# A change to a kernel

A Trainium2 kernel in Tile for eight cores. Each change is traced through the code before it is run; then its result is given, and at the end why.

## The inputs

From the reference program:

~~~python
D_MODEL = 2048
BATCH = 1
SEQ = 256
DEPTH = 1
PLE_DIM = 256
ATTN_HEADS = 8
ATTN_HEAD_DIM = 128
ATTN_BLOCK = 128
MLSTM_HEADS = 4
MLSTM_QK_DIM = 128
MLSTM_V_DIM = 256
MLSTM_CHUNK = 64
CONV_WIDTH = 4
ATTN_WIDTH = ATTN_HEADS * ATTN_HEAD_DIM
MLSTM_QK_WIDTH = MLSTM_HEADS * MLSTM_QK_DIM
MLSTM_WIDTH = MLSTM_HEADS * MLSTM_V_DIM
MIX_WIDTH = ATTN_WIDTH + MLSTM_WIDTH
D_FF = -(-8 * D_MODEL // (3 * 256)) * 256
IN_WIDTHS = (ATTN_WIDTH, ATTN_WIDTH, ATTN_WIDTH, ATTN_HEADS,
             MLSTM_QK_WIDTH, MLSTM_QK_WIDTH, MLSTM_WIDTH, MLSTM_HEADS, MLSTM_HEADS, MLSTM_WIDTH)
IN_COLS = sum(IN_WIDTHS)
EPS = 1e-6
kernel_name = 'fox_mlstm_parallel_hybrid_block'
_first_inputs = setup_float32
_narrow_inputs = setup_float32
~~~

The reference program's inputs, by name, type and shape, before any split over the cores:

~~~text
x: bfloat16 [1, 256, 2048]
p: bfloat16 [1, 1, 256, 256]
w_norm_mix: bfloat16 [1, 2048]
w_in: bfloat16 [1, 2048, 6160]
fox_f_bias: bfloat16 [1, 8]
q_norm_w: bfloat16 [1, 128]
k_norm_w: bfloat16 [1, 128]
mlstm_conv_w: bfloat16 [1, 4, 1024]
mlstm_conv_b: bfloat16 [1, 1024]
mlstm_i_bias: bfloat16 [1, 4]
mlstm_f_bias: bfloat16 [1, 4]
mlstm_out_norm_w: bfloat16 [1, 1024]
w_out: bfloat16 [1, 2048, 2048]
w_norm_ffn: bfloat16 [1, 2048]
w_ffn_gate: bfloat16 [1, 2048, 5632]
w_ffn_up: bfloat16 [1, 2048, 5632]
w_ffn_down: bfloat16 [1, 5632, 2048]
w_norm_ple: bfloat16 [1, 2048]
w_ple_gate: bfloat16 [1, 2048, 2048]
w_ple_proj: bfloat16 [1, 256, 2048]
w_ple_post_norm: bfloat16 [1, 2048]
~~~

## The kernel

This version passes the check below.

~~~python
import concourse.bass as bass
from concourse import mybir
from concourse.replica_groups import get_hbm_peer
BF = mybir.dt.bfloat16
F32 = mybir.dt.float32
ALU = mybir.AluOpType
ACTF = mybir.ActivationFunctionType
AX = mybir.AxisListType
GROUPS = [list(range(8))]
EPS = 1e-6
QS = 128 ** -0.5
BIG = 1e30
D = 2048
NFF = 704
def input_shard_spec():
    c = ("core_a", "core_b", "hbm")
    q = ("hbm", "core_a", "core_b")
    pair = ("core_a", "core_b")
    return {
        "x": (None, None, "hbm"),
        "w_norm_mix": (None, "hbm"),
        "w_in": (None, "hbm", None),
        "fox_f_bias": (None, c),
        "mlstm_i_bias": (None, pair),
        "mlstm_f_bias": (None, pair),
        "mlstm_out_norm_w": (None, c),
        "w_out": (None, None, q),
        "w_norm_ffn": (None, q),
        "w_ffn_gate": (None, None, c),
        "w_ffn_up": (None, None, c),
        "w_ffn_down": (None, c, None),
        "w_norm_ple": (None, q),
        "w_ple_gate": (None, None, q),
        "w_ple_proj": (None, None, q),
        "w_ple_post_norm": (None, q),
    }
class InOrder:
    def __init__(self, tc, eng):
        self.tc, self.eng, self.last = tc, eng, None
    def __getattr__(self, name):
        fn = getattr(self.eng, name)
        def call(*a, **k):
            one = fn(*a, **k)
            ins = getattr(one, "ins", None)
            if ins is not None:
                if self.last is not None:
                    self.tc.add_manual_dep(ins, self.last, mybir.DependencyInfo(mybir.DependencyClass.NoSync,
                                                                                mybir.DependencyReason.DATA))
                self.last = ins.name
            return one
        return call
def kernel(tc, ins, outs):
    nc = tc.nc
    out = outs[0][0]
    V, A, PE, GP, SP = nc.vector, nc.scalar, nc.tensor, nc.gpsimd, nc.sync
    with tc.sbuf_pool(name="sb", bufs=1) as sb, tc.sbuf_pool(name="wk", bufs=2) as wk, tc.sbuf_pool(name="ov", bufs=1) as ov, \
            tc.psum_pool(name="ps", bufs=6) as ps, tc.psum_pool(name="pt", bufs=2) as pt:
        def T(name, shape, dt=F32):
            return sb.tile(shape, dt, name=name)
        def O(name, kb, shape, dt=F32):
            return ov.tile(shape, dt, name=name, offset=int(kb * 1024))
        def P(name, shape=(128, 512), dt=F32):
            return ps.tile(list(shape), dt, name=name, tag="acc")
        def PT(name, shape, dt=BF):
            return pt.tile(list(shape), dt, name=name, tag="tp")
        mm = PE.matmul
        tsl = [slice(0, 128), slice(128, 256)]
        rvg = T("rvg", [128, 8])
        rvq = [T(f"rvq{t}", [128, 2, 1, 128]) for t in range(2)]
        rvm = [T(f"rvm{t}", [128, 2, 128]) for t in range(2)]
        rvv = [T(f"rvv{t}", [128, 2, 1, 128]) for t in range(2)]
        rvo = [T(f"rvo{t}", [128, 1, 128]) for t in range(2)]
        m1 = [T(f"m1{h}", [128, 258], BF) for h in range(2)]
        e1 = [T(f"e1{h}", [128, 8, 258], BF) for h in range(2)]
        m2 = [T(f"m2{h}", [128, 260], BF) for h in range(2)]
        e2 = [T(f"e2{h}", [128, 8, 260], BF) for h in range(2)]
        m3 = [T(f"m3{h}", [128, 8, 256], BF) for h in range(2)]
        e3 = [T(f"e3{h}", [128, 8, 256], BF) for h in range(2)]
        m4 = [T(f"m4{h}", [128, 258], BF) for h in range(2)]
        m5 = [T(f"m5{h}", [128, 256], BF) for h in range(2)]
        shared = [rvg[:]] + [r[:] for r in rvq + rvm + rvv + rvo + e1 + e2 + e3]
        with tc.collective(replica_groups=GROUPS, shared_outs=shared, sems=19) as cc:
            body(tc, ins, out, T, O, P, PT, wk, cc, rvg, rvq, rvm, rvv, rvo, m1, e1, m2, e2, m3, e3, m4, m5)
def body(tc, ins, out, T, O, P, PT, wk, cc, rvg, rvq, rvm, rvv, rvo, m1, e1, m2, e2, m3, e3, m4, m5):
    nc = tc.nc
    GP, SP = nc.gpsimd, nc.sync
    V, A, PE = (InOrder(tc, e) for e in (nc.vector, nc.scalar, nc.tensor))
    mm = PE.matmul
    tsl = [slice(0, 128), slice(128, 256)]
    def swap(i, dst, src):
        for arm in tc.SwitchCoreId([mybir.EngineType.Pool]):
            pr = get_hbm_peer(arm.pa)
            cc.remote_dma(dst, src, remote_sem=cc.sems[i], pid=pr.peer_pid, routing_id=pr.peer_routing_id,
                          dma_engine_mask=pr.peer_dma_mask)
        cc.wait_inc(cc.sems[i], 16, acquire=[dst], expected_ns=1500)
    hist = []
    NOSYNC = mybir.DependencyInfo(mybir.DependencyClass.NoSync, mybir.DependencyReason.DATA)
    SYNC = mybir.DependencyInfo(mybir.DependencyClass.Sync, mybir.DependencyReason.DATA)
    def bulk(dst, src, after=None, depth=3):
        one = SP.dma_start(out=dst, in_=src)
        if hist:
            tc.add_manual_dep(one.ins, hist[-1], NOSYNC)
        if len(hist) >= depth:
            tc.add_manual_dep(one.ins, hist[-depth], SYNC)
        if after is not None:
            tc.add_manual_dep(one.ins, after, SYNC)
        hist.append(one.ins.name)
    xsrc = ins["x"][0].rearrange("(t p) d -> p t d", p=128)
    x = O("x", 24, [128, 2, 1024], BF)
    prm = T("prm", [8, 128], BF)
    bias = T("bias", [128, 3], BF)
    prm2 = T("prm2", [13, 128], BF)
    A.dma_start(out=prm[:], in_=ins["w_norm_mix"][0].rearrange("(k p) -> k p", p=128))
    for t in range(2):
        SP.dma_start(out=x[:, t, :], in_=xsrc[:, t, :])
    pid = SP.partition_id()
    j2 = pid // 2
    bA = (nc.scalar.partition_id() + 1) % 2
    pidV = nc.vector.partition_id()
    bV, jV = pidV % 2, pidV // 2
    nc.scalar.preload_act_table_set("natural_log_exp_and_others")
    wsrc = ins["w_in"][0].rearrange("(k p) c -> p k c", p=128)
    wb = {}
    woff = {"aq": 0, "ak": 4, "mq": 8, "mk": 10, "mv": 12, "av": 16, "mo": 20}
    wg = T("wg", [128, 8, 4], BF)
    for nm, off, n in (("aq", j2 * 256, 256), ("ak", j2 * 256 + 1024, 256), ("mq", j2 * 128 + 3080, 128),
                       ("mk", j2 * 128 + 3592, 128), ("mv", j2 * 256 + 4104, 256), ("av", j2 * 256 + 2048, 256),
                       ("mo", j2 * 256 + 5136, 256)):
        wb[nm] = O("w_" + nm, woff[nm], [128, 8, n], BF)
        bulk(wb[nm][:], wsrc[:, :, bass.ds(off, n)])
        if nm == "aq":
            for i, goff in enumerate((pid + 3072, j2 + 5132, j2 + 5128, j2 * 2 + (pid + 1) % 2 + 3072)):
                SP.dma_start(out=wg[:, :, i:i + 1], in_=wsrc[:, :, bass.ds(goff, 1)])
    pin = T("pin", [128, 2, 256], BF)
    bulk(pin[:], ins["p"][0, 0].rearrange("(t p) d -> p t d", p=128))
    wpp = T("wpp", [128, 2, 256], BF)
    bulk(wpp[:], ins["w_ple_proj"][0].rearrange("(k p) c -> p k c", p=128))
    wo = T("wo", [128, 16, 256], BF)
    wosrc = ins["w_out"][0].rearrange("(k p) c -> p k c", p=128)
    for i in range(2):
        bulk(wo[:, 8 * i:8 * i + 8, :], wosrc[:, 8 * i:8 * i + 8, :])
    rows = T("rows", [128, 3, 256], BF)
    for i, nm in enumerate(("w_norm_ffn", "w_norm_ple", "w_ple_post_norm")):
        bulk(rows[:, i, :], ins[nm][0:1, :].partition_broadcast(128))
    gsrc = ins["w_ffn_gate"][0].rearrange("(k p) c -> p k c", p=128)
    usrc = ins["w_ffn_up"][0].rearrange("(k p) c -> p k c", p=128)
    wgu = []
    for c0, n in ((0, 256), (256, 256), (512, 192)):
        wgu.append(T(f"wgu{len(wgu)}", [128, 16, 2, n], BF))
    def load_gu(i, k, **how):
        c0, n = ((0, 256), (256, 256), (512, 192))[i]
        bulk(wgu[i][:, k:k + 8, 0, :], gsrc[:, k:k + 8, c0:c0 + n], **how)
        bulk(wgu[i][:, k:k + 8, 1, :], usrc[:, k:k + 8, c0:c0 + n])
    load_gu(0, 0)
    ident = T("ident", [128, 128])
    GP.memset(ident[:], 1.0)
    GP.affine_select(ident[:], ident[:], pattern=[[-1, 128]], compare_op=ALU.is_equal, fill=0.0, base=0,
                     channel_multiplier=1)
    identb = T("identb", [128, 128], BF)
    V.tensor_copy(identb[:], ident[:])
    ones = T("ones", [128, 128])
    V.memset(ones[:], 1.0)
    onesb = T("onesb", [128, 128], BF)
    V.memset(onesb[:], 1.0 / 128)
    onecb = T("onecb", [128, 1], BF)
    V.memset(onecb[:], 1.0)
    zrow = T("zrow", [128, 128])
    V.memset(zrow[:], 0.0)
    nhalf = T("nhalf", [128, 8])
    V.memset(nhalf[:], -0.5)
    pidG = GP.partition_id()
    hdG = (pidG // 2) * 128
    GP.dma_start(out=bias[:, 0:1], in_=ins["fox_f_bias"][0:1, 0:1].partition_broadcast(128))
    GP.dma_start(out=bias[:, 1:2], in_=ins["mlstm_f_bias"][0:1, 0:1].partition_broadcast(128))
    GP.dma_start(out=bias[:, 2:3], in_=ins["mlstm_i_bias"][0:1, 0:1].partition_broadcast(128))
    uext = T("uext", [128, 256])
    nuext = T("nuext", [128, 256])
    GP.memset(uext[:], 1.0)
    GP.affine_select(uext[:, 0:128], uext[:, 0:128], pattern=[[1, 128]], compare_op=ALU.is_ge, fill=0.0, base=0,
                     channel_multiplier=-1)
    for s_ in range(2):
        GP.dma_start(out=prm2[3 + 4 * s_:7 + 4 * s_, :], in_=ins["mlstm_conv_w"][0][:, bass.ds(hdG + 512 * s_, 128)])
        GP.dma_start(out=prm2[11 + s_:12 + s_, :], in_=ins["mlstm_conv_b"][0:1, bass.ds(hdG + 512 * s_, 128)])
    GP.dma_start(out=prm2[0:1, :], in_=ins["q_norm_w"][0:1, :])
    GP.dma_start(out=prm2[1:2, :], in_=ins["k_norm_w"][0:1, :])
    GP.dma_start(out=prm2[2:3, :], in_=ins["mlstm_out_norm_w"][0:1, :])
    maskp = T("maskp", [128, 128])
    GP.memset(maskp[:], 0.0)
    GP.affine_select(maskp[:], maskp[:], pattern=[[1, 128]], compare_op=ALU.is_ge, fill=BIG, base=0,
                     channel_multiplier=-1)
    maskb = T("maskb", [128, 128], BF)
    GP.memset(maskb[:], 0.0)
    GP.affine_select(maskb[:], maskb[:], pattern=[[-1, 128]], compare_op=ALU.is_ge, fill=-BIG, base=0,
                     channel_multiplier=1)
    up = T("up", [128, 2, 259], BF)
    GP.memset(up[:], 0.0)
    wu = P("wu")
    for i in range(28):
        mm(wu[:, 0:128], identb[:], identb[:], start=True, stop=True)
    prp = PT("prp", [128, 33])
    PE.transpose(prp[:, 0:8], prm[0:8, :], identb[0:8, 0:8])
    wcol = T("wcol", [128, 8])
    V.tensor_copy(wcol[:], prp[:, 0:8])
    ssx = T("ssx", [128, 2])
    V.scalar_tensor_tensor(m3[0][:, 0:4, :].rearrange("p a b -> p (a b)"), x[:, 0, :], 1.0, x[:, 0, :], ALU.mult, ALU.mult, accum_out=ssx[:, 0:1])
    xhi = O("xhi", 28, [128, 8, 256], BF)
    xlo = O("xlo", 32, [128, 8, 256], BF)
    for i in range(2):
        tp = PT("xt", [128, 4, 256])
        for t in range(2):
            for k in range(4):
                kk = 4 * i + k
                PE.transpose(tp[:, k, tsl[t]], x[:, t, kk * 128:(kk + 1) * 128], identb[:])
        for k in range(4):
            kk = 4 * i + k
            A.activation(xhi[:, kk, :], tp[:, k, :], ACTF.Copy, scale=wcol[:, kk:kk + 1])
        for k in range(4):
            kk = 4 * i + k
            V.scalar_tensor_tensor(xlo[:, kk, :], tp[:, k, :], wcol[:, kk:kk + 1], xhi[:, kk, :], ALU.mult,
                                   ALU.subtract)
    A.activation(m3[1][:, 0:4, :].rearrange("p a b -> p (a b)"), x[:, 1, :], ACTF.Square, accum_out=ssx[:, 1:2])
    V.tensor_scalar(nuext[:], uext[:], -1.0, None, op0=ALU.mult)
    sg = T("sg", [128, 2, 4])
    gpd = {}
    def proj_gates():
        gp = P("gp")
        for xx in (xhi, xlo):
            for t in range(2):
                for k in range(8):
                    mm(gp[:, 4 * t:4 * t + 4], xx[:, k, tsl[t]], wg[:, k, :], start=(t == 0 and xx is xhi and k == 0),
                       stop=(t == 1 and xx is xlo and k == 7))
        gpv = gpd[0] = gp[:, 0:8].rearrange("p (t c) -> p t c", t=2)
        V.tensor_copy(sg[:, :, 0:1], gpv[:, :, 3:4])
        V.tensor_copy(sg[:, :, 1:3], gpv[:, :, 1:3])
        V.tensor_copy(sg[:, :, 3:4], ssx[:].rearrange("p (t c) -> p t c", c=1))
        swap(0, rvg[:], sg[:].rearrange("p t c -> p (t c)"))
    psq, psm, psv, pso = {}, {}, {}, {}
    def proj_qk(t, i):
        nm = ("aq", "ak")[i]
        if i == 0:
            psq[t] = P("p_qk", [128, 2, 2, 128])
        p_ = psq[t]
        for xx in (xhi, xlo):
            for h in range(2):
                for k in range(8):
                    mm(p_[:, i, h, :], wb[nm][:, k, h * 128:(h + 1) * 128], xx[:, k, tsl[t]],
                       start=(i == 0 and h == 0 and xx is xhi and k == 0), stop=(i == 1 and h == 1 and xx is xlo and k == 7))
        if i == 1:
            s_ = wk.tile([128, 2, 1, 128], F32, name="sq_")
            A.copy(s_[:], p_[:, :, bass.ds(bA, 1), :])
            swap(1 + 4 * t, rvq[t][:], s_[:])
    def proj_mqk(t):
        p_ = psm[t] = P("p_mqk", [128, 2, 128])
        for i, nm in enumerate(("mq", "mk")):
            for k in range(8):
                mm(p_[:, i, :], wb[nm][:, k, :], xhi[:, k, tsl[t]], start=(k == 0), stop=(k == 7))
        s_ = wk.tile([128, 2, 128], F32, name="sm_")
        A.copy(s_[:], p_[:])
        swap(2 + 4 * t, rvm[t][:], s_[:])
    def proj_v(t):
        p_ = psv[t] = P("p_v", [128, 2, 2, 128])
        for i, nm in enumerate(("mv", "av")):
            for k in range(8):
                mm(p_[:, i, :, :].rearrange("p h c -> p (h c)"), xhi[:, k, tsl[t]], wb[nm][:, k, :], start=(k == 0), stop=(k == 7))
        s_ = wk.tile([128, 2, 1, 128], F32, name="sv_")
        A.copy(s_[:], p_[:, :, bass.ds(bA, 1), :])
        swap(3 + 4 * t, rvv[t][:], s_[:])
    def proj_o(t):
        p_ = pso[t] = P("p_o", [128, 2, 128])
        for h in range(2):
            for k in range(8):
                mm(p_[:, h, :], wb["mo"][:, k, h * 128:(h + 1) * 128], xhi[:, k, tsl[t]], start=(k == 0), stop=(k == 7))
        s_ = wk.tile([128, 1, 128], F32, name="so_")
        A.copy(s_[:], p_[:, bass.ds(bA, 1), :])
        swap(4 + 4 * t, rvo[t][:], s_[:])
    pc = T("pc", [128, 13])
    wqs = T("wqs", [128, 1])
    hcb = T("hcb", [128, 2])
    dg = T("dg", [128, 8, 128], BF)
    def params():
        prp2 = PT("prp2", [128, 33])
        PE.transpose(prp2[:, 0:13], prm2[:], identb[0:13, 0:13])
        V.tensor_copy(pc[:], prp2[:, 0:13])
        V.tensor_scalar(wqs[:], pc[:, 0:1], QS, None, op0=ALU.mult)
        V.tensor_scalar(hcb[:], pc[:, 11:13], -1.0, None, op0=ALU.mult)
        for j in range(8):
            V.tensor_scalar(dg[:, j, :], identb[:], pc[:, 3 + j:4 + j], None, op0=ALU.mult)
    msx = T("msx", [128, 2])
    emsx = T("emsx", [128, 2])
    rstd = T("rstd", [128, 2])
    gt = T("gt", [128, 2, 3])
    lf = T("lf", [128, 2, 2])
    dgr = T("dgr", [128, 2, 128])
    dge = T("dge", [128, 2, 128])
    def gates():
        rv = rvg[:].rearrange("p (t c) -> p t c", t=2)
        V.tensor_tensor(msx[:].rearrange("p (t c) -> p t c", c=1), ssx[:].rearrange("p (t c) -> p t c", c=1), rv[:, :, 3:4], ALU.add)
        V.tensor_scalar(msx[:], msx[:], 1.0 / D, EPS, op0=ALU.mult, op1=ALU.add)
        lnx = T("lnx", [128, 2])
        A.activation(lnx[:], msx[:], ACTF.Ln)
        A.activation(rstd[:], lnx[:], ACTF.Exp, scale=-0.5)
        gs_ = T("gsum", [128, 2, 3])
        V.tensor_tensor(gs_[:], gpd[0][:, :, 0:3], rv[:, :, 0:3], ALU.add)
        V.tensor_scalar(emsx[:], msx[:], EPS, None, op0=ALU.mult)
        for t in range(2):
            V.scalar_tensor_tensor(gt[:, t, :], gs_[:, t, :], rstd[:, t:t + 1], bias[:], ALU.mult, ALU.add)
        gab = T("gab", [128, 2, 2])
        A.activation(gab[:], gt[:, :, 0:2], ACTF.Abs)
        gex = T("gex", [128, 2, 2])
        A.activation(gex[:], gab[:], ACTF.Exp, scale=-1.0)
        gln = T("gln", [128, 2, 2])
        A.activation(gln[:], gex[:], ACTF.Ln, bias=1.0)
        for t in range(2):
            V.tensor_scalar(dgr[:, t, :], ident[:], rstd[:, t:t + 1], None, op0=ALU.mult)
            V.tensor_scalar(dge[:, t, :], ident[:], emsx[:, t:t + 1], None, op0=ALU.mult)
        V.scalar_tensor_tensor(lf[:], gt[:, :, 0:2], 0.0, gln[:], ALU.min, ALU.subtract)
    def bc(ap):
        return ap.to_broadcast([128, 128])
    rrow = T("rrow", [128, 256])
    acol = T("acol", [128, 2])
    mrow = T("mrow", [128, 256])
    enm = T("enm", [128, 256])
    wt = [T("wt0", [128, 1, 128]), T("wt1", [128, 2, 128])]
    def rowscale():
        rrp = P("rrp")
        for t in range(2):
            mm(rrp[:, tsl[t]], ones[:], dgr[:, t, :], start=True, stop=True)
        V.tensor_copy(rrow[:], rrp[:, 0:256])
    def mgates(t):
        ap_ = P("arp")
        f_ = lambda s: bc(lf[:, s, 1:2])
        a, fr = ap_[:, 0:128], ap_[:, 128:256]
        if t == 0:
            mm(a, f_(0), nuext[:, 0:128], start=True, stop=False)
            mm(a, bc(gt[:, 0, 2:3]), ident[:], start=False, stop=True)
            mm(fr, f_(0), uext[:, 0:128], start=True, stop=True)
            mm(ap_[:, 256:257], uext[:, 0:128], lf[:, 0, 1:2], start=True, stop=True)
        else:
            mm(a, f_(0), nuext[:, 128:256], start=True, stop=False)
            mm(a, f_(1), nuext[:, 0:128], start=False, stop=False)
            mm(a, bc(gt[:, 1, 2:3]), ident[:], start=False, stop=True)
            mm(fr, f_(0), uext[:, 128:256], start=True, stop=False)
            mm(fr, f_(1), uext[:, 0:128], start=False, stop=True)
            mm(ap_[:, 256:257], ones[:], lf[:, 0, 1:2], start=True, stop=False)
            mm(ap_[:, 256:257], uext[:, 0:128], lf[:, 1, 1:2], start=False, stop=True)
        V.tensor_tensor(acol[:, t:t + 1], gt[:, t, 2:3], ap_[:, 256:257], ALU.subtract)
        mr = mrow[:, tsl[t]]
        V.tensor_tensor_scan(mr, a, zrow[:], 0.0 if t == 0 else mrow[:, 127:128], ALU.max, ALU.max)
        V.tensor_tensor(enm[:, tsl[t]], fr, mr, ALU.add)
        A.activation(enm[:, tsl[t]], enm[:, tsl[t]], ACTF.Exp, scale=-1.0)
        if t == 1:
            A.activation(wt[1][:, 0, :], mr, ACTF.Exp, scale=-1.0, bias=acol[:, 0:1])
        V.tensor_tensor(wt[t][:, t, :], mr, maskp[:], ALU.add)
        A.activation(wt[t][:, t, :], wt[t][:, t, :], ACTF.Exp, scale=-1.0, bias=acol[:, t:t + 1])
    def put_stat(m, c, s_):
        V.tensor_copy(m[:, c:c + 1], s_)
        V.tensor_tensor(m[:, c + 1:c + 2], s_, m[:, c:c + 1], ALU.subtract)
    qk = T("qk", [128, 2, 256])
    def qk_norm(t):
        qr = wk.tile([128, 2, 128], F32, name="qr")
        V.tensor_tensor(qr[:].rearrange("p i (o c) -> p i o c", o=1), psq[t][:, :, bass.ds(bV, 1), :], rvq[t][:], ALU.add)
        sq = wk.tile([128, 2, 128], BF, name="sq")
        A.activation(sq[:], qr[:], ACTF.Square)
        qp = P("qp", [128, 2, 128])
        for i in range(2):
            mm(qp[:, i, :], ones[:], dge[:, t, :], start=True, stop=False)
            mm(qp[:, i, :], onesb[:], sq[:, i, :], start=False, stop=True)
        rq = wk.tile([128, 2, 128], F32, name="rq")
        A.activation(rq[:], qp[:], ACTF.Ln)
        A.activation(rq[:], rq[:], ACTF.Exp, scale=-0.5)
        for i in range(2):
            V.scalar_tensor_tensor(qk[:, i, tsl[t]], qr[:, i, :], wqs[:] if i == 0 else pc[:, 1:2], rq[:, i, :],
                                   ALU.mult, ALU.mult)
    vm = T("vm", [128, 2, 128])
    va = T("va", [128, 2, 128], BF)
    def v_sum(t):
        vs = wk.tile([128, 2, 128], F32, name="vs")
        V.tensor_tensor(vs[:].rearrange("p i (o c) -> p i o c", o=1), psv[t][:, :, bass.ds(bV, 1), :], rvv[t][:], ALU.add)
        A.activation(vm[:, t, :], vs[:, 0, :], ACTF.Copy, scale=rstd[:, t:t + 1])
        A.activation(va[:, t, :], vs[:, 1, :], ACTF.Copy, scale=rstd[:, t:t + 1])
    atn = {}
    def attn_logits(t):
        n = 128 * (t + 1)
        lp = P("lp")
        mm(lp[:, 0:n], bc(lf[:, 0, 0:1]), nuext[:, 0:n], start=True, stop=False)
        if t == 1:
            mm(lp[:, 128:256], bc(lf[:, 1, 0:1]), nuext[:, 0:128], start=False, stop=False)
        mm(lp[:, t * 128:n], identb[:], maskb[:], start=False, stop=False)
        mm(lp[:, 0:n], qk[:, 0, tsl[t]], qk[:, 1, 0:n], start=False, stop=True)
        nmx = wk.tile([128, 1], F32, name="nmx")
        V.tensor_reduce(nmx[:], lp[:, 0:n], axis=AX.X, op=ALU.max, negate=True)
        pr = wk.tile([128, 256], F32, name="pr")
        rs = wk.tile([128, 1], F32, name="rs")
        A.activation(pr[:, 0:n], lp[:, 0:n], ACTF.Exp, bias=nmx[:], accum_out=rs[:])
        V.reciprocal(rs[:], rs[:])
        pb = wk.tile([128, 256], BF, name="pb")
        V.tensor_scalar(pb[:, 0:n], pr[:, 0:n], rs[:], None, op0=ALU.mult)
        atn[t] = pb
    def attn_pt(t):
        pb = atn[t]
        ptt = PT("ptt", [128, 2, 128])
        for s in range(t + 1):
            PE.transpose(ptt[:, s, :], pb[:, s * 128:(s + 1) * 128], identb[:])
        pbt = wk.tile([128, 2, 128], BF, name="pbt")
        V.tensor_copy(pbt[:, 0:t + 1, :], ptt[:, 0:t + 1, :])
        atn[t] = pbt
    def attn_pv(t):
        pbt = atn[t]
        op = P("op")
        for s in range(t + 1):
            mm(op[:, 0:128], va[:, s, :], pbt[:, s, :], start=(s == 0), stop=(s == t))
        A.copy(m1[t][:, 0:128], op[:, 0:128])
    mqk = T("mqk", [128, 2, 256], BF)
    st = [T("st0", [128, 1, 128]), T("st1", [128, 2, 128])]
    hm = T("hm", [128, 256])
    def conv(t):
        us = wk.tile([128, 2, 128], F32, name="us")
        V.tensor_tensor(us[:], psm[t][:], rvm[t][:], ALU.add)
        V.tensor_tensor(up[:, :, 3 + 128 * t:131 + 128 * t], us[:], rrow[:, tsl[t]].rearrange("p (o c) -> p o c", o=1).to_broadcast([128, 2, 128]), ALU.mult)
        zp = P("zp", [128, 2, 128])
        for i in range(2):
            for j in range(4):
                mm(zp[:, i, :], dg[:, 4 * i + j, :], up[:, i, j + 128 * t:j + 128 * t + 128], start=(j == 0), stop=(j == 3))
        th = wk.tile([128, 2, 128], F32, name="th")
        for i in range(2):
            A.activation(th[:, i, :], zp[:, i, :], ACTF.Exp, scale=-1.0, bias=hcb[:, i:i + 1])
        V.tensor_scalar(th[:], th[:], 1e18, None, op0=ALU.min)
        A.activation(th[:], th[:], ACTF.Ln, bias=1.0)
        A.activation(th[:], th[:], ACTF.Exp, scale=-1.0)
        for i in range(2):
            V.scalar_tensor_tensor(mqk[:, i, tsl[t]], zp[:, i, :], pc[:, 11 + i:12 + i], th[:, i, :], ALU.add, ALU.mult)
    def scores(t):
        sp = P("sp", [128, 2, 128])
        for s in range(t + 1):
            mm(sp[:, s, :], mqk[:, 1, tsl[s]], mqk[:, 0, tsl[t]], start=True, stop=True)
        V.scalar_tensor_tensor(st[t][:], sp[:, 0:t + 1, :], QS, wt[t][:], ALU.mult, ALU.mult)
    def numden(t):
        nd = P("nd", [128, 2, 128])
        for s in range(t + 1):
            mm(nd[:, 0, :], ones[:], st[t][:, s, :], start=(s == 0), stop=(s == t))
        for s in range(t + 1):
            mm(nd[:, 1, :], vm[:, s, :], st[t][:, s, :], start=(s == 0), stop=(s == t))
        hden = wk.tile([128, 128], F32, name="hden")
        V.tensor_tensor(hden[:], nd[:, 0, :], enm[:, tsl[t]], ALU.max)
        V.scalar_tensor_tensor(hden[:], nd[:, 0, :], -1.0, hden[:], ALU.mult, ALU.max)
        V.reciprocal(hden[:], hden[:])
        V.tensor_tensor(hm[:, tsl[t]], nd[:, 1, :], hden[:], ALU.mult)
        hsq = wk.tile([128, 128], BF, name="hsq")
        A.activation(hsq[:], hm[:, tsl[t]], ACTF.Square)
        return hsq
    def ogate(t):
        mog = wk.tile([128, 128], F32, name="mog")
        V.tensor_tensor(mog[:].rearrange("p (o c) -> p o c", o=1), pso[t][:, bass.ds(bV, 1), :], rvo[t][:], ALU.add)
        V.tensor_tensor(mog[:], mog[:], rrow[:, tsl[t]], ALU.mult)
        A.activation(mog[:], mog[:], ACTF.Exp, scale=-1.0)
        V.tensor_scalar(mog[:], mog[:], 1e18, None, op0=ALU.min)
        A.activation(mog[:], mog[:], ACTF.Ln, bias=1.0)
        A.activation(mog[:], mog[:], ACTF.Exp, scale=-1.0)
        return mog
    def mout(t, hsq, mog):
        ssp = P("ssp")
        mm(ssp[:, 0:1], hsq[:], onecb[:], start=True, stop=True)
        V.scalar_tensor_tensor(m1[t][:, 128:256], hm[:, tsl[t]], pc[:, 2:3], mog[:], ALU.mult, ALU.mult)
        put_stat(m1[t], 256, ssp[:, 0:1])
    er = T("er", [128, 2, 256])
    xs = T("xs", [128, 2, 256], BF)
    def ebranch():
        V.tensor_copy(xs[:], x[:, :, bass.ds(jV * 256, 256)])
        ptp = PT("ptp", [128, 2, 256])
        for t in range(2):
            for k in range(2):
                PE.transpose(ptp[:, k, tsl[t]], pin[:, t, k * 128:(k + 1) * 128], identb[:])
        pT = T("pT", [128, 2, 256], BF)
        A.copy(pT[:], ptp[:])
        for t in range(2):
            ep = P("ep")
            for k in range(2):
                mm(ep[:, 0:256], pT[:, k, tsl[t]], wpp[:, k, :], start=(k == 0), stop=(k == 1))
            A.copy(er[:, t, :], ep[:, 0:256])
            junk2 = wk.tile([128, 256], F32, name="junk2", tag="junk")
            ess = wk.tile([128, 1], F32, name="ess")
            A.activation(junk2[:], er[:, t, :], ACTF.Square, accum_out=ess[:])
            put_stat(m2[t], 258, ess[:])
    def bcast(i, dst, src):
        cc.remote_dma_broadcast_einops(dst, src[:], remote_sem=cc.sems[9 + i], repeat="R p f -> S p R f")
        cc.wait_inc(cc.sems[9 + i], 16, acquire=[dst])
    def a2a(i, dst, src):
        n_ = cc.remote_dma_broadcast_einops(dst[:], src[:], remote_sem=cc.sems[9 + i], rearrange="R p S f -> S p R f")
        cc.wait_inc(cc.sems[9 + i], n_, acquire=[dst[:]])
    def kslot(e, k):
        kb = k // 2
        return e[:, (kb % 4) * 2 + kb // 4, (k % 2) * 128:(k % 2) * 128 + 128]
    def qblk(r):
        return (r % 2) * 4 + r // 2
    def stat(name, ap, cnt, n_, act_=False):
        r = T(name, [128, n_])
        V.tensor_scalar(r[:], ap, 1.0 / cnt, EPS, op0=ALU.mult, op1=ALU.add)
        if act_:
            A.activation(r[:], r[:], ACTF.Ln)
            A.activation(r[:], r[:], ACTF.Exp, scale=-0.5)
        else:
            GP.tensor_tensor(r[:], r[:], nhalf[:, 0:n_], ALU.pow)
        return r
    x2 = T("x2", [128, 2, 256])
    ew = T("ew", [128, 2, 256])
    rb = T("rb", [128, 2, 128])
    def half_out(h):
        e = e1[h]
        mst = wk.tile([128, 4], F32, name="mst")
        one = nc.vector.tensor_reduce(mst[:], e[:, :, 256:258].rearrange("p (j t) x -> p j t x", t=2), axis=AX.XY, op=ALU.add)
        tc.add_manual_dep(one.ins, V.last, NOSYNC)
        V.last = one.ins.name
        rm = stat(f"rm{h}", mst[:], 256, 4, h == 0)
        pa = P("pa")
        for r in range(8):
            mm(pa[:, 0:256], e[:, r, 0:128], wo[:, r, :], start=(r == 0), stop=(r == 7))
        V.tensor_tensor(x2[:, h, :], pa[:, 0:256], xs[:, h, :], ALU.add)
        for j in range(4):
            pj = P("pj")
            for i in range(2):
                r = 2 * j + i
                mm(pj[:, 0:256], e[:, r, 128:256], wo[:, 8 + r, :], start=(i == 0), stop=(i == 1))
            V.scalar_tensor_tensor(x2[:, h, :], pj[:, 0:256], rm[:, j:j + 1], x2[:, h, :], ALU.mult, ALU.add)
        return one.ins.name
    def send_x2(h):
        send_norm(x2[:, h, :], rows[:, 0, :], m2[h])
        bcast(2 + h, e2[h][:], m2[h])
    def send_norm(src, wrow, m):
        xw = wk.tile([128, 256], BF, name="xw")
        V.tensor_tensor(xw[:], src, wrow, ALU.mult)
        junk3 = wk.tile([128, 256], F32, name="junk3", tag="junk")
        ss = wk.tile([128, 1], F32, name="ss")
        A.activation(junk3[:], src, ACTF.Square, accum_out=ss[:])
        tp = PT("tp2", [128, 256])
        for i in range(2):
            PE.transpose(tp[:, i * 128:(i + 1) * 128], xw[:, i * 128:(i + 1) * 128], identb[:])
        V.tensor_copy(m[:, 0:256], tp[:])
        put_stat(m, 256, ss[:])
    def rowstat(name, e):
        s = wk.tile([128, 1], F32, name="s_" + name)
        V.tensor_reduce(s[:], e[:, :, 256:258], axis=AX.XY, op=ALU.add)
        return stat(name, s[:], D, 1)
    act = O("act", 24, [128, 2, 6, 128], BF)
    def gu_scale(h):
        e = e2[h]
        r2 = rowstat(f"r2{h}", e)
        dgx = wk.tile([128, 128], F32, name="dgx")
        V.tensor_scalar(dgx[:], ident[:], r2[:], None, op0=ALU.mult)
        rp = P("rp")
        mm(rp[:, 0:128], ones[:], dgx[:], start=True, stop=True)
        V.tensor_copy(rb[:, h, :], rp[:, 0:128])
        ess = wk.tile([128, 1], F32, name="ess2")
        V.tensor_reduce(ess[:], e[:, :, 258:260], axis=AX.XY, op=ALU.add)
        re = stat(f"re{h}", ess[:], D, 1)
        V.tensor_scalar(re[:], re[:], 0.5, None, op0=ALU.mult)
        V.scalar_tensor_tensor(ew[:, h, :], er[:, h, :], re[:], rows[:, 2, :], ALU.mult, ALU.mult)
    def gu_tile(h, j):
        e = e2[h]
        gu = P("gu", [128, 2, 128])
        gs = wk.tile([128, 2, 128], F32, name="gs")
        sl = wk.tile([128, 128], F32, name="sl")
        ex = lambda k: kslot(e, k)
        w, c = wgu[j // 2], (j % 2) * 128
        for i in range(2):
            for k in range(16):
                mm(gu[:, i, :], w[:, k, i, c:c + 128], ex(k), start=(k == 0), stop=(k == 15))
            if i == 0 and j == 0:
                gu_scale(h)
        V.tensor_tensor(gs[:], gu[:], rb[:, h:h + 1, :].to_broadcast([128, 2, 128]), ALU.mult)
        A.activation(sl[:], gs[:, 0, :], ACTF.Silu)
        V.tensor_tensor(act[:, h, j, :], sl[:], gs[:, 1, :], ALU.mult)
    def gu_last(h):
        e = e2[h]
        w = wgu[2][:].rearrange("p k i c -> p k (i c)")
        gu = P("gu", [128, 3, 128])
        gs = wk.tile([128, 3, 128], F32, name="gs3")
        sl = wk.tile([128, 2, 128], F32, name="sl2")
        for i in range(3):
            for k in range(16):
                mm(gu[:, i, :], w[:, k, i * 128:(i + 1) * 128], kslot(e, k),
                   start=(k == 0), stop=(k == 15))
        V.tensor_tensor(gs[:], gu[:], rb[:, h:h + 1, :].to_broadcast([128, 3, 128]), ALU.mult)
        A.activation(sl[:], gs[:, 0:2, :], ACTF.Silu)
        V.tensor_tensor(act[0:64, h, 4, :], sl[0:64, 0, :], gs[64:128, 1, :], ALU.mult)
        V.tensor_tensor(act[64:128, h, 4, :], sl[64:128, 0, :], gs[0:64, 2, :], ALU.mult)
        V.tensor_tensor(act[0:64, h, 5, :], sl[0:64, 1, :], gs[64:128, 2, :], ALU.mult)
    def down(h, c):
        dp = P("dp")
        for j in range(6):
            kk = 128 if j < 5 else 64
            mm(dp[:], act[0:kk, h, j, :], wd[0:kk, j, c * 512:(c + 1) * 512], start=(j == 0), stop=(j == 5))
        b = c // 2
        j0 = 2 * (c % 2)
        dst = m3[h][:].rearrange("p (j b) f -> p b j f", b=2)[:, b, j0:j0 + 2, :]
        src = dp[:].rearrange("p (j f) -> p j f", j=2)
        if c % 2 == 0:
            A.copy(dst, src)
        else:
            V.tensor_copy(dst, src)
    x3 = T("x3", [128, 2, 256])
    def half_x3(h):
        xp = P("xp")
        for r in range(8):
            mm(xp[:, 0:256], identb[:], e3[h][:, r, :], start=(r == 0), stop=(r == 7))
        V.tensor_tensor(x3[:, h, :], xp[:, 0:256], x2[:, h, :], ALU.add)
        send_norm(x3[:, h, :], rows[:, 1, :], m4[h])
        bcast(6 + h, e2[h][:, :, 0:258], m4[h])
    def half_ple(h):
        e = e2[h]
        zp = P("zp2")
        for k in range(16):
            mm(zp[:, 0:256], kslot(e, k), wpg[:, k, :], start=(k == 0), stop=(k == 15))
        r3 = rowstat(f"r3{h}", e)
        V.tensor_scalar(r3[:], r3[:], 0.5, None, op0=ALU.mult)
        tg = wk.tile([128, 256], F32, name="tg")
        A.activation(tg[:], zp[:, 0:256], ACTF.Tanh, scale=r3[:])
        V.scalar_tensor_tensor(tg[:], tg[:], 1.0, ew[:, h, :], ALU.add, ALU.mult)
        V.tensor_tensor(m5[h][:], tg[:], x3[:, h, :], ALU.add)
        bcast(8 + h, e1[h][:, :, 0:256], m5[h])
        for b in range(2):
            eng = SP if b == 0 else A
            eng.dma_start(out=out[h * 128:(h + 1) * 128, b * 1024:(b + 1) * 1024].rearrange("p (j f) -> p j f", j=4),
                          in_=e1[h][:].rearrange("p (j b) f -> p b j f", b=2)[:, b, :, 0:256])
    proj_qk(0, 0)
    proj_gates()
    proj_qk(0, 1)
    params()
    proj_mqk(0)
    proj_v(0)
    gates()
    proj_o(0)
    rowscale()
    mgates(0)
    proj_qk(1, 0)
    qk_norm(0)
    proj_qk(1, 1)
    conv(0)
    attn_logits(0)
    proj_mqk(1)
    v_sum(0)
    scores(0)
    attn_pt(0)
    proj_v(1)
    mog = ogate(0)
    hsq = numden(0)
    attn_pv(0)
    proj_o(1)
    mout(0, hsq, mog)
    bcast(0, e1[0][:], m1[0])
    mgates(1)
    qk_norm(1)
    conv(1)
    ebranch()
    attn_logits(1)
    v_sum(1)
    scores(1)
    got = half_out(0)
    load_gu(0, 8, after=got)
    load_gu(1, 0)
    load_gu(1, 8)
    load_gu(2, 0)
    load_gu(2, 8)
    attn_pt(1)
    hsq = numden(1)
    send_x2(0)
    mog = ogate(1)
    attn_pv(1)
    mout(1, hsq, mog)
    bcast(1, e1[1][:], m1[1])
    wd = O("wd", 0, [128, 6, D], BF)
    dsrc = ins["w_ffn_down"][0]
    for i in range(5):
        bulk(wd[:, i, :], dsrc[i * 128:(i + 1) * 128, :])
    bulk(wd[0:64, 5, :], dsrc[640:704, :])
    wpg = O("wpg", 28, [128, 16, 256], BF)
    pgsrc = ins["w_ple_gate"][0].rearrange("(k p) c -> p k c", p=128)
    for i in range(2):
        bulk(wpg[:, 8 * i:8 * i + 8, :], pgsrc[:, 8 * i:8 * i + 8, :])
    gu_tile(0, 0)
    gu_tile(0, 1)
    half_out(1)
    gu_tile(0, 2)
    send_x2(1)
    gu_tile(0, 3)
    gu_last(0)
    for j in range(4):
        gu_tile(1, j)
    gu_last(1)
    for c in range(4):
        down(0, c)
    a2a(4, e3[0], m3[0])
    down(1, 0)
    down(1, 1)
    half_x3(0)
    down(1, 2)
    down(1, 3)
    a2a(5, e3[1], m3[1])
    half_ple(0)
    half_x3(1)
    half_ple(1)
~~~

## The check

Each version is built for the chip and then run in the instruction-level simulator with its race detector on. The run must end, and the outputs must be finite and agree with the reference within bounds. A version can fail by a data race, a semaphore race, a deadlock, NaN or inf, wrong values, a read of memory that it has not written, or a refusal by the build. The simulator fills memory that was never written with NaN and refuses most reads of bytes that still belong to an earlier tile. Tile gives a tile its slot at its first write; tiles of one tag take their slots in the order in which the code first writes them, while other ready work may be reordered; a deadlock over slots is found when the kernel is built.

## Change 1, to the kernel above

~~~diff
--- before.py
+++ after.py
@@ -72,8 +72,8 @@
         rvo = [T(f"rvo{t}", [128, 1, 128]) for t in range(2)]
         m1 = [T(f"m1{h}", [128, 258], BF) for h in range(2)]
         e1 = [T(f"e1{h}", [128, 8, 258], BF) for h in range(2)]
-        m2 = [T(f"m2{h}", [128, 260], BF) for h in range(2)]
-        e2 = [T(f"e2{h}", [128, 8, 260], BF) for h in range(2)]
+        m2 = [T(f"m2{h}", [128, 258 + 4 * h], BF) for h in range(2)]
+        e2 = [T(f"e2{h}", [128, 8, 258 + 4 * h], BF) for h in range(2)]
         m3 = [T(f"m3{h}", [128, 8, 256], BF) for h in range(2)]
         e3 = [T(f"e3{h}", [128, 8, 256], BF) for h in range(2)]
         m4 = [T(f"m4{h}", [128, 258], BF) for h in range(2)]
@@ -245,34 +245,43 @@
                 for k in range(8):
                     mm(p_[:, i, h, :], wb[nm][:, k, h * 128:(h + 1) * 128], xx[:, k, tsl[t]],
                        start=(i == 0 and h == 0 and xx is xhi and k == 0), stop=(i == 1 and h == 1 and xx is xlo and k == 7))
-        if i == 1:
-            s_ = wk.tile([128, 2, 1, 128], F32, name="sq_")
-            A.copy(s_[:], p_[:, :, bass.ds(bA, 1), :])
-            swap(1 + 4 * t, rvq[t][:], s_[:])
+                if i == 1 and h == 1 and xx is xlo:
+                    s_ = wk.tile([128, 2, 1, 128], F32, name="sq_")
+                    A.copy(s_[:], p_[:, :, bass.ds(bA, 1), :])
+                    swap(1 + 4 * t, rvq[t][:], s_[:])
+                yield
     def proj_mqk(t):
         p_ = psm[t] = P("p_mqk", [128, 2, 128])
         for i, nm in enumerate(("mq", "mk")):
             for k in range(8):
                 mm(p_[:, i, :], wb[nm][:, k, :], xhi[:, k, tsl[t]], start=(k == 0), stop=(k == 7))
-        s_ = wk.tile([128, 2, 128], F32, name="sm_")
-        A.copy(s_[:], p_[:])
-        swap(2 + 4 * t, rvm[t][:], s_[:])
+            if i == 1:
+                s_ = wk.tile([128, 2, 128], F32, name="sm_")
+                A.copy(s_[:], p_[:])
+                swap(2 + 4 * t, rvm[t][:], s_[:])
+            yield
     def proj_v(t):
         p_ = psv[t] = P("p_v", [128, 2, 2, 128])
         for i, nm in enumerate(("mv", "av")):
             for k in range(8):
                 mm(p_[:, i, :, :].rearrange("p h c -> p (h c)"), xhi[:, k, tsl[t]], wb[nm][:, k, :], start=(k == 0), stop=(k == 7))
-        s_ = wk.tile([128, 2, 1, 128], F32, name="sv_")
-        A.copy(s_[:], p_[:, :, bass.ds(bA, 1), :])
-        swap(3 + 4 * t, rvv[t][:], s_[:])
+                if k == 3:
+                    yield
+            if i == 1:
+                s_ = wk.tile([128, 2, 1, 128], F32, name="sv_")
+                A.copy(s_[:], p_[:, :, bass.ds(bA, 1), :])
+                swap(3 + 4 * t, rvv[t][:], s_[:])
+            yield
     def proj_o(t):
         p_ = pso[t] = P("p_o", [128, 2, 128])
         for h in range(2):
             for k in range(8):
                 mm(p_[:, h, :], wb["mo"][:, k, h * 128:(h + 1) * 128], xhi[:, k, tsl[t]], start=(k == 0), stop=(k == 7))
-        s_ = wk.tile([128, 1, 128], F32, name="so_")
-        A.copy(s_[:], p_[:, bass.ds(bA, 1), :])
-        swap(4 + 4 * t, rvo[t][:], s_[:])
+            if h == 1:
+                s_ = wk.tile([128, 1, 128], F32, name="so_")
+                A.copy(s_[:], p_[:, bass.ds(bA, 1), :])
+                swap(4 + 4 * t, rvo[t][:], s_[:])
+            yield
     pc = T("pc", [128, 13])
     wqs = T("wqs", [128, 1])
     hcb = T("hcb", [128, 2])
@@ -356,15 +365,18 @@
         V.tensor_copy(m[:, c:c + 1], s_)
         V.tensor_tensor(m[:, c + 1:c + 2], s_, m[:, c:c + 1], ALU.subtract)
     qk = T("qk", [128, 2, 256])
-    def qk_norm(t):
-        qr = wk.tile([128, 2, 128], F32, name="qr")
+    tmp = {}
+    def qkn1(t):
+        qr = tmp["qr", t] = wk.tile([128, 2, 128], F32, name="qr")
         V.tensor_tensor(qr[:].rearrange("p i (o c) -> p i o c", o=1), psq[t][:, :, bass.ds(bV, 1), :], rvq[t][:], ALU.add)
         sq = wk.tile([128, 2, 128], BF, name="sq")
         A.activation(sq[:], qr[:], ACTF.Square)
-        qp = P("qp", [128, 2, 128])
+        qp = tmp["qp", t] = P("qp", [128, 2, 128])
         for i in range(2):
             mm(qp[:, i, :], ones[:], dge[:, t, :], start=True, stop=False)
             mm(qp[:, i, :], onesb[:], sq[:, i, :], start=False, stop=True)
+    def qkn2(t):
+        qr, qp = tmp["qr", t], tmp["qp", t]
         rq = wk.tile([128, 2, 128], F32, name="rq")
         A.activation(rq[:], qp[:], ACTF.Ln)
         A.activation(rq[:], rq[:], ACTF.Exp, scale=-0.5)
@@ -379,14 +391,17 @@
         A.activation(vm[:, t, :], vs[:, 0, :], ACTF.Copy, scale=rstd[:, t:t + 1])
         A.activation(va[:, t, :], vs[:, 1, :], ACTF.Copy, scale=rstd[:, t:t + 1])
     atn = {}
-    def attn_logits(t):
+    def lg1(t):
         n = 128 * (t + 1)
-        lp = P("lp")
+        lp = tmp["lp", t] = P("lp")
         mm(lp[:, 0:n], bc(lf[:, 0, 0:1]), nuext[:, 0:n], start=True, stop=False)
         if t == 1:
             mm(lp[:, 128:256], bc(lf[:, 1, 0:1]), nuext[:, 0:128], start=False, stop=False)
         mm(lp[:, t * 128:n], identb[:], maskb[:], start=False, stop=False)
         mm(lp[:, 0:n], qk[:, 0, tsl[t]], qk[:, 1, 0:n], start=False, stop=True)
+    def lg2(t):
+        n = 128 * (t + 1)
+        lp = tmp["lp", t]
         nmx = wk.tile([128, 1], F32, name="nmx")
         V.tensor_reduce(nmx[:], lp[:, 0:n], axis=AX.X, op=ALU.max, negate=True)
         pr = wk.tile([128, 256], F32, name="pr")
@@ -413,20 +428,25 @@
     mqk = T("mqk", [128, 2, 256], BF)
     st = [T("st0", [128, 1, 128]), T("st1", [128, 2, 128])]
     hm = T("hm", [128, 256])
-    def conv(t):
+    def cv1(t):
         us = wk.tile([128, 2, 128], F32, name="us")
         V.tensor_tensor(us[:], psm[t][:], rvm[t][:], ALU.add)
         V.tensor_tensor(up[:, :, 3 + 128 * t:131 + 128 * t], us[:], rrow[:, tsl[t]].rearrange("p (o c) -> p o c", o=1).to_broadcast([128, 2, 128]), ALU.mult)
-        zp = P("zp", [128, 2, 128])
+    def cvz(t):
+        zp = tmp["zp", t] = P("zp", [128, 2, 128])
         for i in range(2):
             for j in range(4):
                 mm(zp[:, i, :], dg[:, 4 * i + j, :], up[:, i, j + 128 * t:j + 128 * t + 128], start=(j == 0), stop=(j == 3))
-        th = wk.tile([128, 2, 128], F32, name="th")
+    def cv2(t):
+        zp = tmp["zp", t]
+        th = tmp["th", t] = wk.tile([128, 2, 128], F32, name="th")
         for i in range(2):
             A.activation(th[:, i, :], zp[:, i, :], ACTF.Exp, scale=-1.0, bias=hcb[:, i:i + 1])
         V.tensor_scalar(th[:], th[:], 1e18, None, op0=ALU.min)
         A.activation(th[:], th[:], ACTF.Ln, bias=1.0)
         A.activation(th[:], th[:], ACTF.Exp, scale=-1.0)
+    def cv3(t):
+        zp, th = tmp["zp", t], tmp["th", t]
         for i in range(2):
             V.scalar_tensor_tensor(mqk[:, i, tsl[t]], zp[:, i, :], pc[:, 11 + i:12 + i], th[:, i, :], ALU.add, ALU.mult)
     def scores(t):
@@ -434,30 +454,33 @@
         for s in range(t + 1):
             mm(sp[:, s, :], mqk[:, 1, tsl[s]], mqk[:, 0, tsl[t]], start=True, stop=True)
         V.scalar_tensor_tensor(st[t][:], sp[:, 0:t + 1, :], QS, wt[t][:], ALU.mult, ALU.mult)
-    def numden(t):
-        nd = P("nd", [128, 2, 128])
+    def nd1(t):
+        nd = tmp["nd", t] = P("nd", [128, 2, 128])
         for s in range(t + 1):
             mm(nd[:, 0, :], ones[:], st[t][:, s, :], start=(s == 0), stop=(s == t))
         for s in range(t + 1):
             mm(nd[:, 1, :], vm[:, s, :], st[t][:, s, :], start=(s == 0), stop=(s == t))
+    def nd2(t):
+        nd = tmp["nd", t]
         hden = wk.tile([128, 128], F32, name="hden")
         V.tensor_tensor(hden[:], nd[:, 0, :], enm[:, tsl[t]], ALU.max)
         V.scalar_tensor_tensor(hden[:], nd[:, 0, :], -1.0, hden[:], ALU.mult, ALU.max)
         V.reciprocal(hden[:], hden[:])
         V.tensor_tensor(hm[:, tsl[t]], nd[:, 1, :], hden[:], ALU.mult)
-        hsq = wk.tile([128, 128], BF, name="hsq")
+        hsq = tmp["hsq", t] = wk.tile([128, 128], BF, name="hsq")
         A.activation(hsq[:], hm[:, tsl[t]], ACTF.Square)
-        return hsq
-    def ogate(t):
-        mog = wk.tile([128, 128], F32, name="mog")
+    def og1(t):
+        mog = tmp["mog", t] = wk.tile([128, 128], F32, name="mog")
         V.tensor_tensor(mog[:].rearrange("p (o c) -> p o c", o=1), pso[t][:, bass.ds(bV, 1), :], rvo[t][:], ALU.add)
         V.tensor_tensor(mog[:], mog[:], rrow[:, tsl[t]], ALU.mult)
+    def og2(t):
+        mog = tmp["mog", t]
         A.activation(mog[:], mog[:], ACTF.Exp, scale=-1.0)
         V.tensor_scalar(mog[:], mog[:], 1e18, None, op0=ALU.min)
         A.activation(mog[:], mog[:], ACTF.Ln, bias=1.0)
         A.activation(mog[:], mog[:], ACTF.Exp, scale=-1.0)
-        return mog
-    def mout(t, hsq, mog):
+    def mout(t):
+        hsq, mog = tmp["hsq", t], tmp["mog", t]
         ssp = P("ssp")
         mm(ssp[:, 0:1], hsq[:], onecb[:], start=True, stop=True)
         V.scalar_tensor_tensor(m1[t][:, 128:256], hm[:, tsl[t]], pc[:, 2:3], mog[:], ALU.mult, ALU.mult)
@@ -480,7 +503,7 @@
             junk2 = wk.tile([128, 256], F32, name="junk2", tag="junk")
             ess = wk.tile([128, 1], F32, name="ess")
             A.activation(junk2[:], er[:, t, :], ACTF.Square, accum_out=ess[:])
-            put_stat(m2[t], 258, ess[:])
+            put_stat(m2[1], 258 + 2 * t, ess[:])
     def bcast(i, dst, src):
         cc.remote_dma_broadcast_einops(dst, src[:], remote_sem=cc.sems[9 + i], repeat="R p f -> S p R f")
         cc.wait_inc(cc.sems[9 + i], 16, acquire=[dst])
@@ -549,11 +572,13 @@
         rp = P("rp")
         mm(rp[:, 0:128], ones[:], dgx[:], start=True, stop=True)
         V.tensor_copy(rb[:, h, :], rp[:, 0:128])
-        ess = wk.tile([128, 1], F32, name="ess2")
-        V.tensor_reduce(ess[:], e[:, :, 258:260], axis=AX.XY, op=ALU.add)
-        re = stat(f"re{h}", ess[:], D, 1)
-        V.tensor_scalar(re[:], re[:], 0.5, None, op0=ALU.mult)
-        V.scalar_tensor_tensor(ew[:, h, :], er[:, h, :], re[:], rows[:, 2, :], ALU.mult, ALU.mult)
+    def eweight():
+        for t in range(2):
+            ess = wk.tile([128, 1], F32, name="ess2")
+            V.tensor_reduce(ess[:], e2[1][:, :, 258 + 2 * t:260 + 2 * t], axis=AX.XY, op=ALU.add)
+            re = stat(f"re{t}", ess[:], D, 1)
+            V.tensor_scalar(re[:], re[:], 0.5, None, op0=ALU.mult)
+            V.scalar_tensor_tensor(ew[:, t, :], er[:, t, :], re[:], rows[:, 2, :], ALU.mult, ALU.mult)
     def gu_tile(h, j):
         e = e2[h]
         gu = P("gu", [128, 2, 128])
@@ -621,39 +646,64 @@
             eng = SP if b == 0 else A
             eng.dma_start(out=out[h * 128:(h + 1) * 128, b * 1024:(b + 1) * 1024].rearrange("p (j f) -> p j f", j=4),
                           in_=e1[h][:].rearrange("p (j b) f -> p b j f", b=2)[:, b, :, 0:256])
-    proj_qk(0, 0)
+    def run(g):
+        for _ in g:
+            pass
+    def second():
+        for g in (proj_qk(1, 0), proj_qk(1, 1), proj_mqk(1), proj_v(1), proj_o(1)):
+            yield from g
+    rest = second()
+    def fill(n):
+        for _ in range(n):
+            next(rest, None)
+    run(proj_qk(0, 0))
+    params()
     proj_gates()
-    proj_qk(0, 1)
-    params()
-    proj_mqk(0)
-    proj_v(0)
+    run(proj_qk(0, 1))
     gates()
-    proj_o(0)
+    run(proj_mqk(0))
+    run(proj_v(0))
     rowscale()
+    qkn1(0)
     mgates(0)
-    proj_qk(1, 0)
-    qk_norm(0)
-    proj_qk(1, 1)
-    conv(0)
-    attn_logits(0)
-    proj_mqk(1)
+    run(proj_o(0))
+    cv1(0)
+    cvz(0)
+    qkn2(0)
+    fill(1)
+    cv2(0)
+    lg1(0)
+    lg2(0)
+    fill(3)
+    cv3(0)
     v_sum(0)
     scores(0)
+    og1(0)
+    fill(2)
     attn_pt(0)
-    proj_v(1)
-    mog = ogate(0)
-    hsq = numden(0)
+    og2(0)
+    nd1(0)
+    nd2(0)
+    fill(2)
     attn_pv(0)
-    proj_o(1)
-    mout(0, hsq, mog)
+    fill(3)
+    mout(0)
     bcast(0, e1[0][:], m1[0])
     mgates(1)
-    qk_norm(1)
-    conv(1)
-    ebranch()
-    attn_logits(1)
+    qkn1(1)
+    fill(3)
+    cv1(1)
+    cvz(1)
+    qkn2(1)
+    fill(4)
+    cv2(1)
+    lg1(1)
     v_sum(1)
+    lg2(1)
+    cv3(1)
     scores(1)
+    og1(1)
+    og2(1)
     got = half_out(0)
     load_gu(0, 8, after=got)
     load_gu(1, 0)
@@ -661,12 +711,13 @@
     load_gu(2, 0)
     load_gu(2, 8)
     attn_pt(1)
-    hsq = numden(1)
     send_x2(0)
-    mog = ogate(1)
+    nd1(1)
     attn_pv(1)
-    mout(1, hsq, mog)
+    nd2(1)
+    mout(1)
     bcast(1, e1[1][:], m1[1])
+    ebranch()
     wd = O("wd", 0, [128, 6, D], BF)
     dsrc = ins["w_ffn_down"][0]
     for i in range(5):
@@ -683,7 +734,9 @@
     send_x2(1)
     gu_tile(0, 3)
     gu_last(0)
-    for j in range(4):
+    gu_tile(1, 0)
+    eweight()
+    for j in range(1, 4):
         gu_tile(1, j)
     gu_last(1)
     for c in range(4):
~~~

### Trace

1. The diff, in order.
   - `m2`/`e2` go from 260 columns to `258 + 4 * h`: 258 for half 0, 262 for half 1.
   - `proj_qk`, `proj_mqk`, `proj_v` and `proj_o` become generators. Their copy and `swap` move inside the loops, on the same semaphores 1 to 8.
   - `qk_norm`, `attn_logits`, `conv`, `numden` and `ogate` are split into parts that pass tiles through `tmp` (PSUM tag "acc" and `wk` names).
   - `ebranch` puts both row statistics into `m2[1]` at `258 + 2 * t`.
   - The `ew` computation leaves `gu_scale` for a new `eweight`, which reads `e2[1]`.
   - The driver uses `run` and `fill`. `params` moves before `proj_gates`, `ebranch()` moves behind `bcast(1, ...)`, and `eweight()` follows `gu_tile(1, 0)`.

2. Widths. `send_norm` writes `m[:, 0:256]` and `put_stat(m, 256, ...)` writes 256 and 257, so `m2[0]` is full at 258. For half 1, `put_stat(m2[1], 258 + 2 * t, ...)` writes 258, 259 at t=0 and 260, 261 at t=1; the last index is 261 of 262. The broadcasts at `bcast(2 + h, e2[h][:], m2[h])` have equal widths on both sides. `bcast(6 + h, e2[h][:, :, 0:258], m4[h])` fits both. Rows are 516 and 524 bytes and the elements are bf16, so alignment to the element size holds. This closes.

3. Generator counts. In `proj_qk` the `yield` sits after the k loop, inside xx and h: 4 segments. `proj_mqk` has 2. `proj_v` yields at k=3 and after each i: 4. `proj_o` has 2. `second()` therefore has 4+4+2+4+2 = 16 segments. The fills are 1, 3, 2, 2, 3 (11 in total), then 3 (14), then 4, of which two are used and two meet `next(rest, None)` on an exhausted generator.
   - Is `psq[1]` finished before `qkn1(1)`? Segment 8 ends `proj_qk(1, 1)`, and 11 have run.
   - Is `psm[1]` finished before `cv1(1)`? Segment 10 ends it.
   - Is `psv[1]` finished before `v_sum(1)`? Segment 14 ends it.
   - `pso[1]` ends at segment 16, before `og1(1)`.
   Each swap is issued in the segment that ends its tile, before its `yield`. The first proj groups are drained by `run`. Nothing is left unissued.

4. Accumulation across yields. Can a filler in between clear a partial sum's bits? The Trainium skill, PSUM page, says a `first_mm` clears the whole 2 KiB bank on the quadrants it writes. Each "acc" tile has its own bank, and two live tiles do not share one. `psq` sets `start` only once, at i=0, h=0, xhi, k=0, and matmuls for other tiles between its segments leave its bits alone. `proj_v` split at k=3 has only its own group open. Closed.

5. PSUM slots, 6 of "acc", walked in order.
   - Before `qkn1(0)`, `gp` is released by `gates`; q0, m0 and v0 are held, and `rrp` comes and goes.
   - `qkn1(0)` adds qp and its add ends q0. `mgates(0)` adds arp: m0, v0, qp, arp. `proj_o(0)` adds o0 after arp is read.
   - `cv1(0)` ends m0, `cvz(0)` adds zp, `qkn2(0)` ends qp, and `fill(1)` adds q1. `lg1(0)` gives v0, o0, zp, q1, lp: five.
   - `lg2`, `cv3`, `v_sum` and `og1` then release lp, zp, v0 and o0.
   - In the second half, the largest set at `lg1(1)` is v1, zp, o1, lp.
   No first write needs a seventh slot whose release is coded later. The "tp" tiles are each read directly after being written. No slot cycle appears.

6. `wk` tiles kept in `tmp`: `qr`, `th`, `mog` and `hsq` are each made twice, on two slots, so neither evicts the other. "junk" now goes junk3 (`send_x2(0)`), junk2, junk2, and each is used at once by one activation. Fine.

7. Early `params()`: `prm2` is filled by the GP DMAs and `identb` is written in the prologue, both coded before it. `pc` and `wqs` then precede `qkn2(0)`, and `hcb` precedes `cv2(0)`.

8. The moved `ebranch()`. What does it write? Besides its PSUM and `wk` tiles, `xs`, `pT`, `er` and columns 258 to 261 of `m2[1]`.
   - `m2[1]` leaves at `send_x2(1)`, coded after the moved call.
   - `er` is read by `eweight`, coded later still.
   - `xs` is written only by `V.tensor_copy(xs[:], x[:, :, bass.ds(jV * 256, 256)])` in that function. Its reader is in `half_out`: `V.tensor_tensor(x2[:, h, :], pa[:, 0:256], xs[:, h, :], ALU.add)`.
   - The new driver order is `og2(1)`, `got = half_out(0)`, the loads, `attn_pt(1)`, `send_x2(0)`, `nd1(1)`, `attn_pv(1)`, `nd2(1)`, `mout(1)`, `bcast(1, ...)`, `ebranch()`.
   The read for h=0 is thus coded before the only write.

9. Could scheduling or another writer save it? `V` is an `InOrder` wrapper that adds a dependency from each Vector instruction to the previous one, so the copy into `xs` stays behind the read. Dependencies follow code order, which makes the later copy a write after read. No hunk adds another write to `xs`, and the tile is declared once with `T("xs", [128, 2, 256], BF)`. `half_out(0)` therefore adds 256 columns of a tile that has had no first write and hence no slot content. `half_out(1)` comes after `ebranch()` and is sound.

10. `eweight` reads `e2[1]` columns 258 to 261 after `gu_tile(1, 0)` is coded, once broadcast 3 has arrived. The later m4 broadcast covers only 0:258, so those columns survive. `ew` is complete before `half_ple(0)`.

11. Weighing. Widths, generator counts, PSUM slots and semaphores hold. The fault is the `xs` read in `half_out(0)`, ahead of its sole write on one ordered engine; it is met on every schedule. The forecast is a read of unwritten memory. NaN in `x2` would be the sequel if that read were let through.

Verdict before the run: it reads memory that it has not written, or goes out of bounds (chance of passing: 3 in 100).

### Result

The version read memory that it had not written, or went out of bounds.

~~~text
concourse.bass_interp.WorkerFailure: Worker process crashed during simulation: 5 (exit code 1), 6 (exit code 1), 7 (exit code 1), 8 (exit code 1)
Worker 5 raised RuntimeError: Attempt to read data for sbuf tensor xs_328 (id: 92) accessed memory that's uninitialized
(The other workers' errors are in this exception's `raised`, and on stderr.)
~~~

## Trying a fix

Steps 8 and 9 found this fault: the tensor `xs_328` of Worker 5's message is the tile `xs`, read for h=0 ahead of its only write. Only that copy must precede `half_out(0)`, so `ebranch()` can stay behind `bcast(1, ...)`.

~~~diff
--- before.py
+++ after.py
@@ -489,5 +489,4 @@
     xs = T("xs", [128, 2, 256], BF)
     def ebranch():
-        V.tensor_copy(xs[:], x[:, :, bass.ds(jV * 256, 256)])
         ptp = PT("ptp", [128, 2, 256])
         for t in range(2):
@@ -705,4 +704,5 @@
     og1(1)
     og2(1)
+    V.tensor_copy(xs[:], x[:, :, bass.ds(jV * 256, 256)])
     got = half_out(0)
     load_gu(0, 8, after=got)
~~~

Both token halves of `xs` are written before either `half_out` reads them, and `x` is still intact because `act`, which overlaps it, is first written in `gu_tile(0, 0)`. No tile, slot or semaphore is added. The other outputs of `ebranch` still precede `send_x2(1)` and `eweight`. The remaining risk is a race or wrong value in the later phases, which the crash left untested; the changed `m2` and `e2` columns look consistent. Chance of passing: 90 in 100.

The patched version passed the check.

The run confirms that the early copy cures the fault and that the later phases, with the split statistics and `eweight()`, pass the check; the patched version was not run on a chip. The patch moves only the copy that the read needs. It gives up only the late place of one Vector copy: the rest of `ebranch()` stays behind `bcast(1, ...)`. The printed code shows no second place to mend.

## Why change 1 failed

The deciding rule is that Tile takes dependencies in code order, so a later write cannot feed an earlier read. The order of the two comes from the code, and the refusal from the message. Before the change, `ebranch()` stood ahead of `half_out(0)`, and that alone protected the read.

A chip would be harmed too (not run): the residual for tokens 0 to 127 would be whatever bytes lay in `xs`, and it flows through `x2` and `x3` into the output.

The trace in hindsight. The forecast was right. Steps 8 and 9 decided it: the sole writer of `xs` was found inside the moved function, its reader in `half_out`, and the `InOrder` chain was used to rule out reordering.

Recounted: 4+4+2+4+2 gives 16 segments; the fills reach 11, 14 and then 16 with two empty calls; columns end at 261 of 262; rows are 516 and 524 bytes; five "acc" slots are live at `lg1(0)`.

The patched version keeps the generators, the split widths, the early `params()` and `eweight()`, so the doubts closed in steps 2 to 7 and 10 are settled for the simulator. No step rested on left-out lines.

To carry over. When a call to a helper is moved later, list every tile that the helper writes, not only those its name suggests, and check each one's first reader in the new code order.
